# A change to a kernel

A Trainium2 kernel in raw Bass. Each change is traced through the code before it is run; then its result is given, and at the end why.

## The inputs

From the reference program:

~~~python
D_MODEL = 1024
BATCH = 1
SEQ = 256
DEPTH = 2
CTX_LEN = 256
GRID_W = 64
POOL_WIDTH = 512
POOL_WINDOWS = (2, 4, 8, 16)
POOL_GROUPS = len(POOL_WINDOWS)
POOL_GC = POOL_WIDTH // POOL_GROUPS
N_HEADS = 4
HEAD_DIM = 64
V_DIM = 2 * HEAD_DIM
QK_WIDTH = N_HEADS * 2 * HEAD_DIM
ATTN_WIDTH = N_HEADS * V_DIM
MIX_WIDTH = POOL_WIDTH + ATTN_WIDTH
IN_WIDTH = POOL_WIDTH + 2 * QK_WIDTH + ATTN_WIDTH
ROT_AXIS = HEAD_DIM // 2
ROPE_BASE = 10000.0
D_FF = 4 * D_MODEL
Q_BLOCK = 128
N_ADA = 6
EPS = 1e-6
N_EVEN = (DEPTH + 1) // 2
N_ODD = DEPTH // 2
A_HEADS = 8
A_HEAD_DIM = 64
A_WIDTH = A_HEADS * A_HEAD_DIM
MOBA_BLOCK = 256
MOBA_TOPK = 3
Q_CHUNK = 64
ROPE_THETA = 10000.0
B_HEADS = 8
B_HEAD_K = 32
B_HEAD_V = 64
B_KEY_WIDTH = B_HEADS * B_HEAD_K
B_VAL_WIDTH = B_HEADS * B_HEAD_V
GLA_GATE_RANK = 16
GLA_GATE_NORM = 16.0
GLA_CHUNK = 64
MIX_WIDTH_2 = A_WIDTH + B_VAL_WIDTH
EVEN_PROJ = 3 * A_WIDTH + 2 * B_KEY_WIDTH + B_VAL_WIDTH + GLA_GATE_RANK + B_VAL_WIDTH
def setup_inputs(seed=0):
    out = dict(first_inputs(seed))
    for name, value in second_inputs(seed + 1).items():
        if name != "x":
            out[name + "_2"] = value
    return out
def setup_inputs(seed=0):
    import zlib
    import numpy as np
    out = dict(_drawn_inputs(seed))
    spreads = {}
    factors = {'g_mix': 3.302,
     'lam_q2': 2.757,
     'lam_k2': 3.224,
     'g_subln': 4.524,
     'ffn_norm_g_2': 5.909,
     'final_norm_g_2': 22.885,
     'ev_gla_norm_g_2': 3.064,
     'od_b_a_2': 200.0,
     'od_b_x_2': 200.0,
     'od_w_in_2': 26.432,
     'od_conv_w_2': 27.096,
     'od_conv_b_2': 64.0,
     'od_w_a_2': 64.0,
     'od_w_x_2': 64.0,
     'od_lambda_2': 64.0,
     'od_w_out_2': 26.504,
     'ffn_conv_b_2': 3.389}
    for name, (base, spread) in spreads.items():
        noise = np.random.default_rng([zlib.crc32(name.encode()), seed]).standard_normal(out[name].shape)
        drawn = base * np.exp(spread * noise) if base else spread * noise
        out[name] = __import__('jax').numpy.asarray(drawn.astype(out[name].dtype))
    for name, factor in factors.items():
        out[name] = (out[name] * factor).astype(out[name].dtype)
    return out
~~~

## The kernel

This version passes the check below. Parts that the changes do not touch are left out, as marked.

~~~python
import concourse.bass as bass
from concourse import mybir
from contextlib import ExitStack
import math
import numpy as np
F32 = mybir.dt.float32
F32R = mybir.dt.float32r
I32 = mybir.dt.int32
ALU = mybir.AluOpType
ACT = mybir.ActivationFunctionType
AX_X = mybir.AxisListType.X
P = 128
D = 1024
KT = D // P
SEQ = 256
ALLT = 2 * SEQ
# ... lines 17 to 20 left out
N_WOUT = [8, 52]
# ... lines 22 to 60 left out
def build_program(nc, w_stream, w_ada, x_in, vec_in, cst_in, pool_mats, gla_masks, w_pool, w_gk, w_gk2,
                  out):
    ctx = ExitStack()
    with ctx:
        base = (nc.sbuf_base + 31) // 32 * 32
        top = [base]
        def place(name, shape, dt=F32, at=None):
            size = 4
            for d in shape[1:]:
                size *= d
            if at is None:
                at = top[0]
                top[0] += size
            return nc.alloc_sbuf_tensor_at(name, shape, dt, offset=at)
        x = place("x", [P, KT, ALLT])
        h_hi = place("h_hi", [P, KT, ALLT], F32R)
        h_lo = place("h_lo", [P, KT, ALLT], F32R)
        g_base = top[0]
        g_hi = place("g_hi", [P, KT, ALLT], F32R)
        g_lo = place("g_lo", [P, KT, ALLT], F32R)
# ... lines 81 to 85 left out
        acc2 = place("acc2", [P, 2, ALLT])
        a_base = top[0]
        sq = place("sq", [P, 2, 2, ALLT])
# ... lines 89 to 92 left out
        wp = place("wp", [P, 2, 4, P])
# ... lines 94 to 98 left out
        KB = 1024
        ada_r = [place(f"ada_r{i}", [P, KT * CH], at=r_base + 8 * i * KB) for i in range(4)]
        ada_g = [place(f"ada_g{i}", [P, KT * CH], at=g_base + 8 * i * KB) for i in range(4)]
        qT = place("qT", [P, 4, ALLT], at=r_base)
        kT = place("kT", [P, 4, ALLT], at=r_base + 8 * KB)
        v_tok = place("v_tok", [P, 4, 512], at=r_base + 16 * KB)
        u_tok = place("u_tok", [P, 4, 512], at=r_base + 24 * KB)
        h_raw = place("h_raw", [P, 2, ALLT], at=r_base + 18 * KB)
        relu = place("relu", [P, 2, 2, ALLT], at=r_base + 16 * KB)
        relu2 = place("relu2", [P, 2, ALLT], at=r_base + 24 * KB)
# ... lines 109 to 127 left out
        xr = place("xr", [P, KT, SEQ], at=r_base + 8 * KB)
        rg_r = place("rg_r", [P, KT, SEQ], at=r_base + 16 * KB)
        rg_i = place("rg_i", [P, KT, SEQ], at=r_base + 24 * KB)
        prob = place("prob", [P, 2, 2, 512], at=g_base)
        wgt = place("wgt", [P, 2, 512], at=g_base + 8 * KB)
# ... lines 133 to 139 stand in the diff
        y_out = place("y_out", [P, KT, SEQ], at=g_base)
        a_p = place("a_p", [P, 2, 4, SEQ], at=g_base)
        a_pT = place("a_pT", [P, 2, 4, P], at=g_base + 8 * KB)
        a_o = place("a_o", [P, 2, SEQ], at=g_base + 12 * KB)
        attn = place("attn", [P, 4, 2, 2, P], at=g_base)
        attnX = place("attnX", [P, 4, 2, P], at=g_base + 8 * KB)
        dec = place("dec", [P, 2, 2, SEQ], at=g_base + 16 * KB)
        gq = place("gq", [P, 2, 2, SEQ], at=g_base + 24 * KB)
        gk = place("gk", [P, 2, 2, SEQ], at=g_base + 28 * KB)
        b_o = place("b_o", [P, 512], at=g_base + 20 * KB)
        b_sq = place("b_sq", [P, 512], at=g_base + 22 * KB)
        b_raw = place("b_raw", [P, 4, P], at=g_base + 12 * KB)
        gl_e = place("gl_e", [P, 2, SEQ], at=g_base + 12 * KB)
        gl_z = place("gl_z", [P, 2, SEQ], at=g_base + 14 * KB)
        gmask = place("gmask", [P, 8, P], I32, at=a_base)
        xr_hi = place("xr_hi", [P, KT, SEQ], F32R, at=g_base)
        xr_lo = place("xr_lo", [P, KT, SEQ], F32R, at=g_base + 8 * KB)
        rg_a = place("rg_a", [P, KT, SEQ], at=g_base + 16 * KB)
        rg_t = place("rg_t", [P, KT, SEQ], at=g_base + 24 * KB)
        ps = ctx.enter_context(nc.psum_tensor("ps", [P, 8, 512], F32))
# ... lines 160 to 170 left out
        pool_in, glam_in, gk_in = sem("pool_in"), sem("glam_in"), sem("gk_in")
# ... lines 172 to 177 left out
        py_done, py_copied, po_done, po_hi, po_lo = (
            sem("py_done"), sem("py_copied"), sem("po_done"), sem("po_hi"), sem("po_lo"))
        scores, nmax, exps, wgt_ready, wgtT_done, wgtT_copied, pv_done = (
            sem("scores"), sem("nmax"), sem("exps"), sem("wgt_ready"), sem("wgtT_done"), sem("wgtT_copied"),
# ... lines 182 to 208 left out
        def V(name, i=0, n=1):
            return vec[:, VEC[name] + i:VEC[name] + i + n]
        def C(name, n=256):
            return cst[:, CST[name]:CST[name] + n]
        ones, ident, causal = C("ones", P), C("ident", P), C("causal", P)
# ... lines 214 to 217 left out
        S_EPS, S_STD, S_RS, S_MAX, S_Z, S_R, S_NLAM, S_GS = 0, 1, 5, 9, 25, 33, 41, 43
        S_SQRT, S_LE, S_LAMP, S_OSS, S_OSTD, S_ORS = 45, 49, 53, 64, 80, 96
        def sm(c, n=1):
            return small[:, c:c + n]
        S2 = place("small2", [P, 64])
        assert top[0] <= nc.sbuf_usable_end, top[0]
        NORMS = [("mod", 0, 0, ALLT), ("mod", 0, 1, ALLT), ("mod", 1, 0, ALLT), ("mod", 1, 1, SEQ),
# ... lines 225 to 228 left out
        G0 = {"mlp0": 0, "mlp1": 32, "ffn0": 64, "od": 88, "ffn1": 96}
        X_AT = [0, 12, 44, 56, 88, 88, 104, 140, 154, 190]
        MOBA = {("S", 0): 0, ("S", 1): 3, ("S", 2): 6, ("S", 3): 9}
        for _u in range(4):
            MOBA["T", _u], MOBA["V", _u], MOBA["O", _u] = (MOBA["S", _u] + _d for _d in (2, 3, 4))
# ... lines 234 to 239 stand in the diff
        def _(sp):
            sp.dma_start(vec[:, :], vec_in).then_inc(vec_in_s, 16)
            for i in range(ADA_START):
                if i == 4:
                    sp.dma_start(x[:, :, :], x_in).then_inc(x_in_s, 16)
# ... lines 245 to 262 left out
        def _(pool):
            pool.memset(sm(S_EPS), EPS).then_inc(eps_set, 1)
            pool.memset(c_win[:, :, :], 0.0).then_inc(c_zero, 1)
            pool.dma_start(cst[:, :], cst_in).then_inc(cst_in_s, 16)
            for i in range(ADA_WIN):
                pool.wait_ge(ada_done, ADA_START + i - 1 if i >= 2 else 5 + i)
                pool.dma_start(ada_g[i % 2][:, :], w_ada[ADA_START + i]).then_inc(ada_win_in[i % 2], 16)
                if i == 1:
                    pool.wait_ge(ada_done, ADA_START)
                    pool.dma_start(wp[:, :, :, :], w_pool).then_inc(pool_in, 16)
                    pool.dma_start(pmat[:, :, :, :], pool_mats).then_inc(pool_in, 16)
# ... lines 274 to 279 left out
            pool.dma_start(pmat[:, :, :, :], pool_mats).then_inc(pool_in, 16)
# ... lines 281 to 286 left out
        def _(pe):
            mm = nc.tensor.matmul
# ... lines 289 to 294 left out
            def gemm_f(n, hi, lo, cols, ready, at=same, bank=None, free=None, middle=None):
                start_chunk(n, at, free)
                s = n % 2
                bank = 2 * s if bank is None else bank
                for k in range(KT):
                    if k == KT // 2:
                        pe.wait_ge(lo_ready, at(n + 1))
                        if middle is not None:
                            middle()
                    if ready is not None:
                        pe.wait_ge(ready[0], at_of(ready, at)(k + 1))
                    for m in range(2):
                        o = ps[:, bank + m, 0:cols.stop - cols.start]
                        wh, wl = w_hi[:, s, k, m * P:(m + 1) * P], w_lo[:, s, k, m * P:(m + 1) * P]
                        mm(o, wh, hi[:, k, cols], start=(k == 0), stop=False)
                        mm(o, wh, lo[:, k, cols], start=False, stop=False)
                        last = mm(o, wl, hi[:, k, cols], start=False, stop=(k == KT - 1))
                    if k == KT // 2 - 1:
                        last.then_inc(half_used, 1)
                last.then_inc(gemm_done, 1)
            def gemm_f_pair(n, hi, lo, cols, ready, at=same, free=(None, None), early=KT - 2,
                            middle=None):
                def part(n, ks):
                    s = n % 2
                    for k in ks:
                        if k == KT // 2:
                            pe.wait_ge(lo_ready, at(n + 1))
                        if ready is not None:
                            pe.wait_ge(ready[0], at_of(ready, at)(k + 1))
                        for m in range(2):
                            o = ps[:, 2 * s + m, 0:cols.stop - cols.start]
                            wh, wl = w_hi[:, s, k, m * P:(m + 1) * P], w_lo[:, s, k, m * P:(m + 1) * P]
                            mm(o, wh, hi[:, k, cols], start=(k == 0), stop=False)
                            mm(o, wh, lo[:, k, cols], start=False, stop=False)
                            last = mm(o, wl, hi[:, k, cols], start=False, stop=(k == KT - 1))
                        if k == KT // 2 - 1:
                            last.then_inc(half_used, 1)
                    return last
                for c in range(2):
                    start_chunk(n + c, at, free[c])
                    part(n + c, range(early))
                if middle is not None:
                    middle()
                for c in range(2):
                    part(n + c, range(early, KT)).then_inc(gemm_done, 1)
            def gemm_1(n, middle):
# ... lines 341 to 343 left out
                for m in range(2):
                    for k in range(KT):
                        o = ps[:, s, m * SEQ:(m + 1) * SEQ]
                        wh, wl = w_hi[:, s, k, m * P:(m + 1) * P], w_lo[:, s, k, m * P:(m + 1) * P]
                        mm(o, wh, h_hi[:, k, 0:SEQ], start=(k == 0), stop=False)
                        mm(o, wh, h_lo[:, k, 0:SEQ], start=False, stop=False)
                        last = mm(o, wl, h_hi[:, k, 0:SEQ], start=False, stop=(k == KT - 1))
                        if m and k == KT // 2 - 1:
                            last.then_inc(half_used, 1)
                    if m == 0:
                        middle()
# ... lines 355 to 359 left out
            def gemm_t(n, tiles, ready=None, bank=None, free=None, middle=None):
# ... lines 361 to 364 left out
                bank = 2 * s if bank is None else bank
                for i in range(tiles):
                    o = ps[:, bank + i // 2, (i % 2) * CH:(i % 2 + 1) * CH]
                    t = slice(i * P, (i + 1) * P)
                    for k in range(KT):
                        if i == 0 and k == KT // 2:
                            pe.wait_ge(lo_ready, n + 1)
                        mm(o, h_hi[:, k, t], w_hi[:, s, k, :], start=(k == 0), stop=False)
                        mm(o, h_lo[:, k, t], w_hi[:, s, k, :], start=False, stop=False)
                        last = mm(o, h_hi[:, k, t], w_lo[:, s, k, :], start=False, stop=(k == KT - 1))
                        if i == tiles - 1 and k == KT // 2 - 1:
                            last.then_inc(half_used, 1)
                    if i == 0 and middle is not None:
                        middle()
                last.then_inc(gemm_done, 1)
            def ada_chunk(i, group, weights, landed, count):
# ... lines 381 to 383 left out
                for k in range(KT):
                    j = k % 4
                    last = mm(ps[32 * j:32 * j + 32, 7, 0:CH], c_win[:, k, C_ZERO - 2 * i:C_ZERO - 2 * i + 32],
# ... lines 387 to 389 left out
            def ada_columns(group, n, it=None):
                pe.wait_ge(rows_ready, group + 1 if it is None else it + (group + 1))
                pe.wait_ge(ada_ready, group if it is None else it + group)
                for half in range(2):
                    last = mm(ps[:, 6, half * 2 * n:(half + 1) * 2 * n], rows[:, half * P:(half + 1) * P],
                              cst[:, CST["sel"]:CST["sel"] + 2 * n], start=True, stop=True)
                last.then_inc(col_done, 1)
            def norm_sums(k):
# ... lines 398 to 400 left out
                for j in range(nt):
                    for i, part in enumerate((acc2[:, 0], sq[:, 1, 0], sq[:, 1, 1])):
                        last = mm(ps[:, 4, j:j + 1], part[:, j * P:(j + 1) * P], ones[:, 0:1], start=(i == 0), stop=(i == 2))
                last.then_inc(ss_done, 1)
            def norm_broadcast(k):
                nt = NORMS[k][3] // P
                pe.wait_ge(diag_ready, k + 1)
                mm(ps[:, 5, 0:nt * P], ones, diag[:, 0:nt, :], start=True, stop=True).then_inc(rbc_ready, 1)
# ... lines 409 to 442 stand in the diff
                    u, kb = u0 + i, (ALLT - units[i][2]) // P
                    pe.wait_ge(wgt_ready, u + 1)
                    if i:
                        pe.wait_ge(wgtT_copied, u)
                    for b in range(kb):
                        last = nc.tensor.transpose(ps[:, 0, b * P:(b + 1) * P], wgt[:, u % 2, b * P:(b + 1) * P], ident)
                    last.then_inc(wgtT_done, 1)
                def values(i):
                    qt, hd, k0 = units[i]
                    u, kb = u0 + i, (ALLT - k0) // P
                    pe.wait_ge(wgtT_copied, u + 1)
                    if hd == 0 and i >= 4:
                        pe.wait_ge(o_copied, q0 + i // 4)
                    for b in range(kb):
                        last = mm(ps[:, 1, hd * P:(hd + 1) * P], wgtT[:, u % 2, b * P:(b + 1) * P],
                                  v_tok[:, k0 // P + b, hd * P:(hd + 1) * P], start=(b == 0), stop=(b == kb - 1))
                    last.then_inc(pv_done, 1)
# ... lines 460 to 475 stand in the diff
                        outputs(q0 + q)
                    pe.wait_ge(olo_ready, q0 + len(units) // 4)
                pe.wait_ge(o_copied, q0 + len(units) // 4)
                return finish
            pe.wait_ge(c_ready, 1)
            for n in range(ADA_START):
# ... lines 482 to 484 left out
                if n == 1:
                    pe.wait_ge(cst_in_s, 16)
                    pe.wait_ge(lam_prod, 1)
                    mm(ps[:, 0, 0:4], ones, small[:, S_LAMP:S_LAMP + 4], start=True, stop=True).then_inc(lam_sum, 1)
# ... lines 489 to 493 left out
            for l in range(2):
                n0 = N_WIN[l]
                hr = (h_ready, H0[f"win{l}"])
                for c in range(8):
                    n = n0 + c
                    if c < 4:
                        width = ALLT if l == 0 or c >= 2 else SEQ
                        gemm_f(n, h_hi, h_lo, slice(0, width), hr if c == 0 else None)
# ... lines 502 to 504 left out
                        if c in (2, 4, 6):
                            ada_columns(1 + c // 2, 4)
                        for m in range(2):
                            ada_chunk(2 * (c % 2) + m, 2 + c // 2, ada_g[m], ada_win_in[m], 16 * (c + 1))
                if l == 0:
# ... lines 510 to 528 stand in the diff
                    def ada_next(i):
                        if l == 0:
                            ada_chunk(i, it + 6, ada_r[i % 2], ada_mlp_in[i % 2], it * 48 + 16 * (i // 2 + 1))
                    for c in range(8):
                        n = N_MLP[l] + c
                        if c < 4:
                            gemm_f(n, h_hi, h_lo, width, (h_ready, H0[f"mlp{l}"]) if c == 0 else None, at)
                            ada_next(c)
                        elif c == 4:
                            gemm_f_pair(n, g_hi, g_lo, width, (g_ready, G0[f"mlp{l}"], 8, it), at)
                            ada_next(4)
                        elif c > 5:
                            gemm_f(n, g_hi, g_lo, width, None, at)
# ... lines 542 to 547 left out
            def moba(step, u):
                qt, hh, B = u // 2, u % 2, 2 + 3 * (u % 2)
                if step == "S":
# ... lines 551 to 555 left out
                    for j in range(4):
                        r = slice(64 * (j % 2), 64 * (j % 2) + 64)
                        last = mm(ps[:, B + j % 2, j // 2 * SEQ:j // 2 * SEQ + (qt + 1) * P],
                                  aq[r, 2 * hh + j // 2, qt * P:(qt + 1) * P], ak[r, 2 * hh + j // 2, 0:(qt + 1) * P],
                                  start=True, stop=True)
                    last.then_inc(m_scores, 1)
                elif step == "T":
                    pe.wait_ge(m_exp, u + 1)
                    for kb in range(qt + 1):
                        for j in range(4):
                            last = nc.tensor.transpose(ps[:, B + kb, j * P:(j + 1) * P], a_p[:, u % 2, j, kb * P:(kb + 1) * P],
                                                       ident)
                    last.then_inc(m_T, 1)
                elif step == "V":
                    pe.wait_ge(m_Tc, u + 1)
                    for j in range(4):
                        hd = 4 * hh + j
                        for kb in range(qt + 1):
                            last = mm(ps[:, B + 2, j * 64:(j + 1) * 64], a_pT[:, kb, j, :], av[:, kb, hd * 64:(hd + 1) * 64],
                                      start=(kb == 0), stop=(kb == qt))
                    last.then_inc(m_pv, 1)
                else:
                    pe.wait_ge(m_o, u + 1)
                    for i in range(2):
                        last = nc.tensor.transpose(ps[:, B + 2, SEQ + i * P:SEQ + (i + 1) * P], a_o[:, u % 2, i * P:(i + 1) * P],
                                                   ident)
# ... lines 582 to 585 left out
            for c in range(12):
                n = N_EV + c
                if c == 0:
                    gemm_f(n, h_hi, h_lo, slice(0, SEQ), (h_ready, H0["ev"]), bank=2)
                    pe.wait_ge(wgk_lo_ready, 1)
                    for k in range(KT):
                        mm(ps[0:16, 6, 0:SEQ], wgk_hi[:, k, :], h_hi[:, k, 0:SEQ], start=(k == 0), stop=False)
                        mm(ps[0:16, 6, 0:SEQ], wgk_hi[:, k, :], h_lo[:, k, 0:SEQ], start=False, stop=False)
                        last = mm(ps[0:16, 6, 0:SEQ], wgk_lo[:, k, :], h_hi[:, k, 0:SEQ], start=False, stop=(k == KT - 1))
# ... lines 595 to 659 left out
            for w in range(2):
# ... lines 661 to 667 left out
                for b in range(4):
                    for m in range(2):
                        o = ps[:, 4 * (1 - w) + b, m * SEQ:(m + 1) * SEQ]
                        for kk in range(2):
                            k = 2 * b + kk
                            wh, wl = w_hi[:, s, k, m * P:(m + 1) * P], w_lo[:, s, k, m * P:(m + 1) * P]
                            mm(o, wh, xr_hi[:, k, :], start=(kk == 0), stop=False)
                            mm(o, wh, xr_lo[:, k, :], start=False, stop=False)
                            last = mm(o, wl, xr_hi[:, k, :], start=False, stop=(kk == 1))
# ... lines 677 to 679 left out
            for n in N_GATE[1:]:
                if n == N_GATE[2]:
                    pe.wait_ge(sig_i, 2)
                gemm_f(n, h_hi, h_lo, slice(0, SEQ), None)
            gemm_f_pair(N_ODOUT, xr_hi, xr_lo, slice(0, SEQ), (rg_ylo, 0), early=KT // 2)
            for c in (2, 3):
                gemm_f(N_ODOUT + c, xr_hi, xr_lo, slice(0, SEQ), None)
# ... lines 687 to 690 left out
        def _(act):
# ... lines 692 to 695 left out
            def split_hi(n, at=same, it=None, per=0, parts=(0, 1)):
# ... lines 697 to 699 left out
                for part in parts:
# ... lines 701 to 704 left out
                    k = slice(part * KT // 2, (part + 1) * KT // 2)
                    A(w_hi[:, n % 2, k, :].rearrange("p k n -> p (k n)"), w_raw[:, n % 4, k.start * CH:k.stop * CH], ACT.Copy)\
# ... lines 707 to 715 left out
            def norm_root(k):
                w = NORMS[k][3]
                A(sm(S_SQRT), sm(S_EPS), ACT.Sqrt)
                act.wait_ge(ss_done, k + 1)
                A(small[:, S_STD:S_STD + w // P], ps[:, 4, 0:w // P], ACT.Sqrt, bias=sm(S_EPS), scale=1.0 / D)\
# ... lines 721 to 726 left out
            def norm_split(k):
                mode, p1, p2, w = NORMS[k]
                if H_NORM[k] is not None:
                    for t in range(KT):
                        n = KT * H_NORM[k] + t
                        act.wait_ge(norm_raw, n + 1)
                        if mode == "gain":
                            last = A(h_hi[:, t, 0:w], h_raw[:, t % 2, 0:w], ACT.Copy)
                        else:
                            for s in range(w // SEQ):
# ... lines 737 to 755 stand in the diff
                    act.wait_ge(nmax, u + 1)
# ... lines 757 to 763 stand in the diff
                    u, w = u0 + i, ALLT - units[i][2]
                    act.wait_ge(wgtT_done, u + 1)
                    A(wgtT[:, u % 2, 0:w], ps[:, 0, 0:w], ACT.Copy).then_inc(wgtT_copied, 1)
                def copy_o(q):
                    act.wait_ge(pv_done, u0 + 4 * (q - q0 + 1))
                    A(o_raw[:, q - q0, :], ps[:, 1, :], ACT.Copy).then_inc(o_copied, 1)
                def o_squares(q):
                    act.wait_ge(o_copied, q + 1)
                    if q > q0:
                        act.wait_ge(oss_ready, q)
                    A(o_sq[:, :], o_raw[:, q - q0, :], ACT.Square).then_inc(osq_ready, 1)
# ... lines 775 to 791 stand in the diff
                o_squares(q0 + nq - 1)
                A(sm(S_SQRT), sm(S_EPS), ACT.Sqrt)
                act.wait_ge(oss_ready, q0 + nq)
                A(small[:, S_OSTD:S_OSTD + 4 * nq], small[:, S_OSS:S_OSS + 4 * nq], ACT.Sqrt, bias=sm(S_EPS), scale=1.0 / P)\
                    .then_inc(ostd_ready, 1)
                for q in range(nq):
                    out_hi(q0 + q)
# ... lines 799 to 801 left out
            A(c_win[:, :, C_ZERO:C_ZERO + 2], V("c", 0, 16).rearrange("p (k s) -> p k s", s=2), ACT.Silu).then_inc(c_ready, 1)
            act.wait_ge(lam_sum, 1)
            A(sm(S_LE, 4), ps[:, 0, 0:4], ACT.Exp).then_inc(lam_exp, 1)
# ... lines 805 to 807 left out
            norm_root(0)
            split_hi(0)
            split_hi(1, parts=(0,))
            norm_split(0)
            split_hi(1, parts=(1,))
# ... lines 813 to 822 stand in the diff
                    if c < 3:
                        split_hi(n + 2, parts=(1,))
                    squares(2 * l + 1, c, n)
                norm(2 * l + 1, lambda: split_hi(N_MLP[l] + 1, parts=(1,)))
                w = ALLT if l == 0 else SEQ
# ... lines 828 to 858 left out
            def moba(step, u):
                qt, hh, B = u // 2, u % 2, 2 + 3 * (u % 2)
                if step == "S":
                    act.wait_ge(m_max, u + 1)
                    for j in range(4):
                        last = A(a_p[:, u % 2, j, 0:(qt + 1) * P], ps[:, B + j % 2, j // 2 * SEQ:j // 2 * SEQ + (qt + 1) * P],
                                 ACT.Exp, bias=sm(S_MAX + 4 * (u % 2) + 2 * (j % 2) + j // 2), scale=0.125,
                                 accum_out=sm(S_Z + 4 * (u % 2) + j))
                    last.then_inc(m_exp, 1)
                elif step == "T":
# ... lines 869 to 871 left out
                    A(a_pT[:, 0:qt + 1, :, :].rearrange("p k h t -> p k (h t)"), ps[:, B:B + qt + 1, :], ACT.Copy)\
                        .then_inc(m_Tc, 1)
                elif step == "O":
                    act.wait_ge(m_oT, u + 1)
                    t = slice(SEQ + qt * P, SEQ + (qt + 1) * P)
                    A(h_hi[:, 2 * hh:2 * hh + 2, t], ps[:, B + 2, SEQ:2 * SEQ].rearrange("p (i t) -> p i t", i=2), ACT.Copy)\
                        .then_inc(m_hi, 1)
            def decays(lv):
# ... lines 880 to 883 left out
                A(d, d, ACT.Exp, scale=-1.0 / 32).then_inc(l_dec, 1)
            act.wait_ge(gk_in, 32)
            A(wgk_hi[:, :, :], wgk[:, :, :], ACT.Copy).then_inc(wgk_hi_ready, 1)
            for c in range(12):
# ... lines 888 to 892 left out
                if c == 0:
                    act.wait_ge(gk_done, 1)
                    A(gkT[:, :], ps[0:16, 6, 0:SEQ], ACT.Copy).then_inc(gk_copied, 1)
                if c == 2:
# ... lines 897 to 899 left out
                    A(gl_e[:, :, :], gl_e[:, :, :], ACT.Exp, scale=-1.0).then_inc(e_ready, 1)
# ... lines 901 to 917 left out
            for t in range(2):
                act.wait_ge(b_rawr, t + 1)
                A(h_hi[:, 4:8, SEQ + t * P:SEQ + (t + 1) * P], b_raw[:, :, :], ACT.Copy).then_inc(b_hi, 1)
# ... lines 921 to 926 left out
            def ffn(l):
                def body(it, third):
# ... lines 929 to 933 left out
                    for c in range(12):
# ... lines 935 to 941 left out
                        if c < 8:
                            p = c % 2
                            act.wait_ge(gemm_done, at(n + 1))
                            for m in range(2):
                                o = 32 * p + 2 * (c // 2) + m
                                last = A(conv_y[:, p, m, :], ps[:, 2 * (n % 2) + m, 0:SEQ], ACT.Identity,
                                         scale=conv_w[:, o + 16:o + 17], bias=conv_w[:, o + 24:o + 25])
# ... lines 949 to 953 left out
                        if c < 8 and c % 2:
# ... lines 955 to 957 left out
                            A(g_hi[:, c - 1:c + 1, 0:SEQ], ffn_p[:, :, :], ACT.Copy).then_inc(prod_hi, 1)
# ... lines 959 to 963 left out
            A(S2[:, 0:8], V("lam_od", 0, 8), ACT.Abs).then_inc(lam_e, 1)
            act.wait_ge(lam_e, 1)
            A(S2[:, 0:8], S2[:, 0:8], ACT.Exp, scale=-1.0).then_inc(lam_e, 1)
            for c in range(4):
# ... lines 968 to 977 left out
                A(xr_hi[:, 2 * c:2 * c + 2, :], xr[:, 2 * c:2 * c + 2, :], ACT.Copy).then_inc(xc_hi, 1)
# ... lines 979 to 1005 left out
            def y_hi(i):
                act.wait_ge(rg_y, i + 1)
                A(xr_hi[:, RG_TILES[i], :], rg_r[:, RG_TILES[i], :], ACT.Copy).then_inc(rg_yhi, 1)
# ... lines 1009 to 1027 left out
        def _(dve):
            TT, TS, STT, CP = nc.vector.tensor_tensor, nc.vector.tensor_scalar, nc.vector.scalar_tensor_tensor, nc.vector.tensor_copy
# ... lines 1030 to 1052 left out
            def norm_diagonal(k):
# ... lines 1054 to 1057 left out
                TT(diag[:, 0:nt, :], bc(ident, nt), bcl(small[:, S_RS:S_RS + nt], P), ALU.mult).then_inc(diag_ready, 1)
# ... lines 1059 to 1063 left out
            def norm_apply(k):
                mode, p1, p2, w = NORMS[k]
                dve.wait_ge(rbc_ready, k + 1)
                if mode in ("x", "out"):
                    dst, done = (x, x_final) if mode == "x" else (y_out, out_ready)
                    for t in range(KT):
                        STT(dst[:, t, 0:w], x[:, t, 0:w], V(p1, t), ps[:, 5, 0:w], ALU.mult, ALU.mult).then_inc(done, 1)
                    return
                h0 = KT * H_NORM[k]
                def lo(t):
                    dve.wait_ge(norm_hi, h0 + t + 1)
                    if mode == "gain":
                        last = TT(h_lo[:, t, 0:w], h_raw[:, t % 2, 0:w], h_hi[:, t, 0:w].bitcast(F32), ALU.subtract)
                    else:
                        for s in range(w // SEQ):
                            c = slice(s * SEQ, (s + 1) * SEQ)
                            last = STT(h_lo[:, t, c], h_raw[:, t % 2, c], ada[:, p1, 24 * p2 + t, s:s + 1],
                                       h_hi[:, t, c].bitcast(F32), ALU.add, ALU.subtract)
                    last.then_inc(h_ready, 1)
                for t in range(KT):
                    if t >= 2:
                        dve.wait_ge(h_ready, h0 + t - 1)
                    if mode == "gain":
                        STT(h_raw[:, t % 2, 0:w], x[:, t, 0:w], V(p1, t), ps[:, 5, 0:w], ALU.mult, ALU.mult)\
                            .then_inc(norm_raw, 1)
                    else:
                        for s in range(w // SEQ):
                            c = slice(s * SEQ, (s + 1) * SEQ)
                            last = STT(h_raw[:, t % 2, c], x[:, t, c], mod[:, p1, p2, t, s:s + 1], ps[:, 5, c], ALU.mult,
# ... lines 1093 to 1111 left out
            def ada_mod(l, which):
                own.step(TS(mod[:, l, which, :, :], ada[:, l, 8 + 24 * which:16 + 24 * which, :], 1.0, None, ALU.add))
                own.join()
                return TT(mod[:, l, which, :, :], mod[:, l, which, :, :], bcl(V(("g_mix", "g_mlp")[which] + str(l), 0, 8), 2),
                          ALU.mult)
            def rope(dst, c, b, cos, sin, tmp, width, src=None):
# ... lines 1118 to 1120 left out
                for q in range(4):
                    f, t = slice(32 * q, 32 * q + 32), slice(32 * (q ^ 1), 32 * (q ^ 1) + 32)
                    last = TT(tmp[t, :, :], src[f], bc(sin[f, :], 2), ALU.mult)
                if width > SEQ:
                    last = CP(dst[:, 2 * c:2 * c + 2, SEQ:width], ps[:, b:b + 2, SEQ:width])
                return last
            def rope_add(dst, c, tmp, n):
# ... lines 1128 to 1146 stand in the diff
                def weights(i):
                    u, w = u0 + i, ALLT - units[i][2]
                    dve.wait_ge(exps, u + 1)
                    if u:
                        dve.wait_ge(wgt_ready, u)
                    own.step(nc.vector.reciprocal(small[:, S_R:S_R + 2], small[:, S_Z + 2 * (u % 2):S_Z + 2 * (u % 2) + 2]))
                    own.join()
                    own.step(TT(sm(S_R + 1), sm(S_R + 1), sm(S_NLAM + l), ALU.mult))
                    if i >= 2:
                        dve.wait_ge(wgtT_done, u - 1)
                    own.step(TS(wgt[:, u % 2, 0:w], prob[:, u % 2, 0, 0:w], sm(S_R), None, ALU.mult))
                    own.join()
                    STT(wgt[:, u % 2, 0:w], prob[:, u % 2, 1, 0:w], sm(S_R + 1), wgt[:, u % 2, 0:w], ALU.mult, ALU.add)\
                        .then_inc(wgt_ready, 1)
                def o_sums(q):
                    dve.wait_ge(osq_ready, q + 1)
                    c = S_OSS + 4 * (q - q0)
                    nc.vector.tensor_reduce(small[:, c:c + 4], o_sq[:, :].rearrange("p (h d) -> p h d", h=4), AX_X, ALU.add)\
                        .then_inc(oss_ready, 1)
                def normed(q):
                    if q - q0 >= 2:
                        dve.wait_ge(oT_done, q - 1)
                    c = S_ORS + 4 * (q - q0)
                    TT(o_n[:, q % 2, :].rearrange("p (h d) -> p h d", h=4), o_raw[:, q - q0, :].rearrange("p (h d) -> p h d", h=4),
                       bcl(small[:, c:c + 4], P), ALU.mult).then_inc(on_ready, 1)
                def out_lo(q):
# ... lines 1173 to 1190 stand in the diff
                own.join()
                normed(q0)
                for q in range(nq):
                    if q + 1 < nq:
                        normed(q0 + q + 1)
                    out_lo(q0 + q)
            def gated(n, tile0, l, part, at=same):
                dve.wait_ge(gemm_done, at(n + 1))
                for m in range(2):
                    for s in range(2 - l):
                        c = slice(s * SEQ, (s + 1) * SEQ)
                        t = tile0 + m
                        last = STT(x[:, t, c], ps[:, tile0 % 4 + m, c], ada[:, l, part + t, s:s + 1], x[:, t, c],
                                   ALU.mult, ALU.add)
                last.then_inc(psum_free, 1)
            def added(n, tile0, at=same):
                dve.wait_ge(gemm_done, at(n + 1))
                t = slice(tile0, tile0 + 2)
                TT(x[:, t, 0:SEQ], ps[:, 2 * (n % 2):2 * (n % 2) + 2, 0:SEQ], x[:, t, 0:SEQ], ALU.add).then_inc(psum_free, 1)
            dve.wait_ge(vec_in_s, 16)
            for l in range(2):
                last = TT(small[:, S_LAMP + 2 * l:S_LAMP + 2 * l + 2], V(f"lam{l}", 0, 2), V(f"lam{l}", 2, 2), ALU.mult)
            last.then_inc(lam_prod, 1)
            dve.wait_ge(lam_exp, 1)
            for l in range(2):
                own.step(TT(sm(S_NLAM + l), sm(S_LE + 2 * l + 1), sm(S_LE + 2 * l), ALU.subtract))
                own.step(TS(sm(S_GS + l), V(f"g_sub{l}"), 1.0 - LAM_INIT[l], None, ALU.mult))
                own.join()
                own.step(TS(sm(S_NLAM + l), sm(S_NLAM + l), -LAM_INIT[l], None, ALU.add))
# ... lines 1220 to 1234 left out
            for l in range(2):
                cos, sin = C("cos"), C("sin")
                for c in range(8):
# ... lines 1238 to 1241 left out
                    if c < 4:
                        dst = (qT, kT)[c // 2]
                        rope(dst, c % 2, b, cos, sin, rope_tmp, ALLT if l == 0 or c >= 2 else SEQ).then_inc(psum_free, 1)
                        rope_add(dst, c % 2, rope_tmp, n)
                    else:
                        dst = (v_tok, u_tok)[c // 2 - 2]
# ... lines 1248 to 1250 left out
                    split_lo(n + 2, parts=(1,))
                    if l == 0:
                        if c in (2, 4, 6):
                            ada_columns(0, 1 + c // 2, 4, 8 + 4 * c)
                        if c % 2:
# ... lines 1256 to 1265 stand in the diff
                    split_lo(n + 2, parts=(0,))
                    gated(n, 2 * c, l, 16)
                    if c < 3:
                        split_lo(n + 2, parts=(1,))
                    if c:
# ... lines 1271 to 1276 left out
                w = ALLT if l == 0 else SEQ
                per = 8
                def quarter(it, q):
                    def at(n):
                        return n + per * q if it is None else it * per + n
                    for c in range(8):
# ... lines 1283 to 1285 left out
                        if c < 4:
# ... lines 1287 to 1295 left out
                            TT(g_lo[:, 2 * c:2 * c + 2, 0:w], relu2[:, :, 0:w], g_hi[:, 2 * c:2 * c + 2, 0:w].bitcast(F32),
                               ALU.subtract).then_inc(g_ready, 2)
# ... lines 1298 to 1325 left out
            def moba(step, u):
                qt, hh, B, m4 = u // 2, u % 2, 2 + 3 * (u % 2), 4 * (u % 2)
                t = slice(SEQ + qt * P, SEQ + (qt + 1) * P)
                if step == "S":
                    dve.wait_ge(m_scores, u + 1)
                    s4 = ps[:, B:B + 2, :].rearrange("p b (c x) -> p b c x", c=2)
                    for b in range(2):
                        d = s4[:, b, :, qt * P:(qt + 1) * P]
# ... lines 1334 to 1347 left out
                elif step == "O":
                    dve.wait_ge(m_hi, u + 1)
                    TT(h_lo[:, 2 * hh:2 * hh + 2, t], ps[:, B + 2, SEQ:2 * SEQ].rearrange("p (i t) -> p i t", i=2),
                       h_hi[:, 2 * hh:2 * hh + 2, t].bitcast(F32), ALU.subtract).then_inc(m_lo, 1)
# ... lines 1352 to 1365 left out
            TT(wgk_lo[:, :, :], wgk[:, :, :], wgk_hi[:, :, :].bitcast(F32), ALU.subtract).then_inc(wgk_lo_ready, 1)
# ... lines 1367 to 1442 left out
            for t in range(2):
# ... lines 1444 to 1451 left out
                TT(h_lo[:, 4:8, c], b_raw[:, :, :], h_hi[:, 4:8, c].bitcast(F32), ALU.subtract).then_inc(b_lo, 1)
# ... lines 1453 to 1460 left out
            def ffn(l):
                def body(it, third):
# ... lines 1463 to 1471 left out
                    for c in range(12):
# ... lines 1473 to 1494 left out
                        if c < 8 and c % 2:
# ... lines 1496 to 1498 left out
                            TT(g_lo[:, c - 1:c + 1, 0:SEQ], ffn_p[:, :, :], g_hi[:, c - 1:c + 1, 0:SEQ].bitcast(F32),
                               ALU.subtract).then_inc(g_ready, 2)
# ... lines 1501 to 1525 left out
            for c in range(4):
# ... lines 1527 to 1543 left out
                TT(xr_lo[:, t, :], xr[:, t, :], xr_hi[:, t, :].bitcast(F32), ALU.subtract).then_inc(g_ready, 2)
# ... lines 1545 to 1551 left out
            def decay(half):
# ... lines 1553 to 1556 left out
                STT(rg_t[:, t, :], rg_r[:, t, :], 1.0, rg_t[:, t, :], ALU.add, ALU.mult).then_inc(rg_s, 1)
# ... lines 1558 to 1570 left out
            def y_lo(i):
                dve.wait_ge(rg_yhi, i + 1)
                t = RG_TILES[i]
                TT(xr_lo[:, t, :], rg_r[:, t, :], xr_hi[:, t, :].bitcast(F32), ALU.subtract).then_inc(rg_ylo, t.stop - t.start)
# ... lines 1575 to 1727 left out
~~~

## The check

Each version is built for the chip and then run in the instruction-level simulator with its race detector on. The run must end, and the outputs must be finite and agree with the reference within bounds. A version can fail by a data race, a semaphore race, a deadlock, NaN or inf, wrong values, a read of memory that it has not written, or a refusal by the build. The simulator fills memory that was never written with NaN and refuses most reads of bytes that still belong to an earlier tile.

## Change 1, to the kernel above

~~~diff
--- before.py
+++ after.py
@@ -133,7 +133,7 @@
         wgtT = place("wgtT", [P, 2, 512], at=g_base + 12 * KB)
         o_sq = place("o_sq", [P, 512], at=g_base + 16 * KB)
         o_n = place("o_n", [P, 2, 512], at=g_base + 18 * KB)
-        o_raw = place("o_raw", [P, 4, 512], at=g_base + 24 * KB)
+        o_raw = place("o_raw", [P, 4, 512], at=a_base)
         rope_tmp = place("rope_tmp", [P, 2, SEQ], at=g_base + 20 * KB)
         pool_y = place("pool_y", [P, 2, SEQ], at=g_base + 22 * KB)
         pmat = place("pmat", [P, 2, 4, SEQ], at=g_base + 24 * KB)
@@ -234,6 +234,9 @@
         def moba_steps(c, end):
             slot = 2 * (c - 6) + 2 + end if c >= 6 else c - 4 if end else None
             return sorted((step for step, at in MOBA.items() if at == slot), key=lambda step: step[1])
+        UNITS = [[(qt, hd, 0 if qt < 2 else SEQ) for qt in range(4) for hd in range(4)],
+                 [(qt, hd, 0) for qt in range(2) for hd in range(4)]]
+        POOLS = [[(g, s) for g in range(4) for s in range(2)], [(g, 0) for g in range(4)]]
         RG_TILES = [slice(0, 4), slice(4, 6), slice(6, 8)]
         block = ctx.enter_context(nc.Block())
         @block.sync
@@ -409,34 +412,27 @@
             def norm(k):
                 norm_sums(k)
                 norm_broadcast(k)
-            def pooling(streams, m0, bank):
-                def mix_out(m, g):
-                    pe.wait_ge(py_copied, m + 1)
-                    if m - m0 >= 2:
-                        pe.wait_ge(po_lo, m - 1)
-                    mm(ps[:, bank + m % 2, 0:SEQ], wp[:, m0 // 8, g, :], pool_y[:, m % 2, :], start=True, stop=True)\
-                        .then_inc(po_done, 1)
-                todo = [(g, s) for g in range(4) for s in range(streams)]
-                for i, (g, s) in enumerate(todo):
-                    m = m0 + i
-                    if i >= 2:
-                        pe.wait_ge(py_copied, m - 1)
-                    for t in range(2):
-                        last = mm(ps[:, m % 2, 0:SEQ], u_tok[:, 2 * s + t, g * P:(g + 1) * P], pmat[:, t, g, :],
-                                  start=(t == 0), stop=(t == 1))
-                    last.then_inc(py_done, 1)
-                    if i:
-                        mix_out(m - 1, todo[i - 1][0])
-                mix_out(m0 + len(todo) - 1, todo[-1][0])
-            def attention(units, u0, q0, pool):
+            def pool_mean(m, g, s):
+                if m:
+                    pe.wait_ge(py_copied, m)
+                for t in range(2):
+                    last = mm(ps[:, 6, 0:SEQ], u_tok[:, 2 * s + t, g * P:(g + 1) * P], pmat[:, t, g, :],
+                              start=(t == 0), stop=(t == 1))
+                last.then_inc(py_done, 1)
+            def pool_mix(m, g, s):
+                pe.wait_ge(py_copied, m + 1)
+                if m:
+                    pe.wait_ge(po_lo, m)
+                mm(ps[:, 7, 0:SEQ], wp[:, m // 8, g, :], pool_y[:, m % 2, :], start=True, stop=True).then_inc(po_done, 1)
+            def attention(units, u0, q0, pools, m0):
                 def score(i):
                     qt, hd, k0 = units[i]
                     u = u0 + i
-                    if i >= 3:
-                        pe.wait_ge(exps, u - 2)
+                    if i >= 2:
+                        pe.wait_ge(exps, u - 1)
                     for a in range(2):
                         r = slice(64 * a, 64 * a + 64)
-                        last = mm(ps[:, 2 + 2 * (u % 3) + a, 0:ALLT - k0], qT[r, hd, qt * P:(qt + 1) * P],
+                        last = mm(ps[:, 2 + 2 * (u % 2) + a, 0:ALLT - k0], qT[r, hd, qt * P:(qt + 1) * P],
                                   kT[r, hd, k0:ALLT], start=True, stop=True)
                     last.then_inc(scores, 1)
                 def transposes(i):
@@ -460,16 +456,19 @@
                 def outputs(q):
                     pe.wait_ge(on_ready, q + 1)
                     for hd in range(4):
-                        last = nc.tensor.transpose(ps[:, 2 + q - q0, hd * P:(hd + 1) * P], o_n[:, q % 2, hd * P:(hd + 1) * P], ident)
+                        last = nc.tensor.transpose(ps[:, 4 + q - q0, hd * P:(hd + 1) * P], o_n[:, q % 2, hd * P:(hd + 1) * P], ident)
                     last.then_inc(oT_done, 1)
                 score(0)
                 score(1)
-                pool()
-                score(2)
                 for i in range(len(units)):
+                    m = m0 + i // 2
+                    if i % 2 == 0:
+                        pool_mean(m, *pools[i // 2])
+                    if i + 2 < len(units):
+                        score(i + 2)
                     transposes(i)
-                    if i + 3 < len(units):
-                        score(i + 3)
+                    if i % 2:
+                        pool_mix(m, *pools[i // 2])
                     values(i)
                 def finish():
                     for q in range(len(units) // 4):
@@ -510,19 +509,13 @@
                     ada_columns(5, 4)
                 pe.wait_ge(psum_free, n0 + 8)
                 pe.wait_ge(ada_ready, 6 + 4 * l)
-                def pool():
-                    pe.wait_ge(pool_in, 32 + 16 * l)
-                    pooling(2 - l, 8 * l, (6, 2)[l])
-                    pe.wait_ge(po_lo, 8 + 4 * l)
-                if l == 0:
-                    finish = attention([(qt, hd, 0 if qt < 2 else SEQ) for qt in range(4) for hd in range(4)], 0, 0, pool)
-                else:
-                    finish = attention([(qt, hd, 0) for qt in range(2) for hd in range(4)], 16, 4, pool)
-                for c in range(4):
-                    n = N_WOUT[l] + c
-                    gemm_f(n, h_hi, h_lo, slice(0, ALLT if l == 0 else SEQ), None, middle=finish if c == 0 else None)
+                pe.wait_ge(pool_in, 32 + 16 * l)
+                finish = attention(UNITS[l], 16 * l, 4 * l, POOLS[l], 8 * l)
+                width = slice(0, ALLT if l == 0 else SEQ)
+                gemm_f_pair(N_WOUT[l], h_hi, h_lo, width, None, early=KT // 2, middle=finish)
+                for c in (2, 3):
+                    gemm_f(N_WOUT[l] + c, h_hi, h_lo, width, None)
                 norm(2 * l + 1)
-                width = slice(0, ALLT if l == 0 else SEQ)
                 with pe.Fori(0, 4) as it:
                     def at(n):
                         return it * 8 + n
@@ -737,19 +730,12 @@
                                 c = slice(s * SEQ, (s + 1) * SEQ)
                                 last = A(h_hi[:, t, c], h_raw[:, t % 2, c], ACT.Identity, bias=ada[:, p1, 24 * p2 + t, s:s + 1])
                         last.then_inc(norm_hi, 1)
-            def pooling(streams, m0, l):
-                todo = [(g, s) for g in range(4) for s in range(streams)]
-                def scaled(m, g, s):
-                    act.wait_ge(po_done, m + 1)
-                    A(h_hi[:, g, s * SEQ:(s + 1) * SEQ], ps[:, (6, 2)[l] + m % 2, 0:SEQ], ACT.Copy, scale=V(f"s_pool{l}", g))\
-                        .then_inc(po_hi, 1)
-                for i, (g, s) in enumerate(todo):
-                    m = m0 + i
-                    act.wait_ge(py_done, m + 1)
-                    A(pool_y[:, m % 2, :], ps[:, m % 2, 0:SEQ], ACT.Copy).then_inc(py_copied, 1)
-                    if i:
-                        scaled(m - 1, *todo[i - 1])
-                scaled(m0 + len(todo) - 1, *todo[-1])
+            def pool_mean(m):
+                act.wait_ge(py_done, m + 1)
+                A(pool_y[:, m % 2, :], ps[:, 6, 0:SEQ], ACT.Copy).then_inc(py_copied, 1)
+            def pool_scaled(m, l, g, s):
+                act.wait_ge(po_done, m + 1)
+                A(h_hi[:, g, s * SEQ:(s + 1) * SEQ], ps[:, 7, 0:SEQ], ACT.Copy, scale=V(f"s_pool{l}", g)).then_inc(po_hi, 1)
             def attention(units, u0, q0, l):
                 def exponentials(i):
                     u, w = u0 + i, ALLT - units[i][2]
@@ -757,7 +743,7 @@
                     if i >= 2:
                         act.wait_ge(wgt_ready, u - 1)
                     for a in range(2):
-                        last = A(prob[:, u % 2, a, 0:w], ps[:, 2 + 2 * (u % 3) + a, 0:w], ACT.Exp,
+                        last = A(prob[:, u % 2, a, 0:w], ps[:, 2 + 2 * (u % 2) + a, 0:w], ACT.Exp,
                                  bias=sm(S_MAX + 2 * (u % 4) + a), scale=0.125, accum_out=sm(S_Z + 2 * (u % 2) + a))
                     last.then_inc(exps, 1)
                 def copyT(i):
@@ -775,17 +761,21 @@
                 def out_hi(q):
                     act.wait_ge(oT_done, q + 1)
                     qt = units[4 * (q - q0)][0]
-                    A(h_hi[:, 4:8, qt * P:(qt + 1) * P], ps[:, 2 + q - q0, :].rearrange("p (h t) -> p h t", h=4), ACT.Copy,
+                    A(h_hi[:, 4:8, qt * P:(qt + 1) * P], ps[:, 4 + q - q0, :].rearrange("p (h t) -> p h t", h=4), ACT.Copy,
                       scale=small[:, S_GS + l:S_GS + l + 1]).then_inc(ohi_ready, 1)
                 nq = len(units) // 4
                 exponentials(0)
-                pooling(2 - l, 8 * l, l)
                 for i in range(len(units)):
+                    m = 8 * l + i // 2
+                    if i % 2 == 0:
+                        pool_mean(m)
                     if i + 1 < len(units):
                         exponentials(i + 1)
                     if i >= 4 and i % 4 == 0:
                         copy_o(q0 + i // 4 - 1)
                     copyT(i)
+                    if i % 2:
+                        pool_scaled(m, l, *POOLS[l][i // 2])
                     if i >= 4 and i % 4 == 0:
                         o_squares(q0 + i // 4 - 1)
                 copy_o(q0 + nq - 1)
@@ -813,10 +803,7 @@
             for l in range(2):
                 for n in range(N_WIN[l], N_WIN[l] + 8):
                     split_hi(n + 2)
-                if l == 0:
-                    attention([(qt, hd, 0 if qt < 2 else SEQ) for qt in range(4) for hd in range(4)], 0, 0, l)
-                else:
-                    attention([(qt, hd, 0) for qt in range(2) for hd in range(4)], 16, 4, l)
+                attention(UNITS[l], 16 * l, 4 * l, l)
                 for c in range(4):
                     n = N_WOUT[l] + c
                     split_hi(n + 2, parts=(0,))
@@ -1128,19 +1115,16 @@
                 dve.wait_ge(psum_free, n + 1)
                 d = dst[:, 2 * c:2 * c + 2, 0:SEQ]
                 own.step(TT(d, d, tmp[:, :, :], ALU.add))
-            def pooling(streams, m0, l):
-                todo = [(g, s) for g in range(4) for s in range(streams)]
-                for i, (g, s) in enumerate(todo):
-                    m = m0 + i
-                    dve.wait_ge(po_hi, m + 1)
-                    c = slice(s * SEQ, (s + 1) * SEQ)
-                    STT(h_lo[:, g, c], ps[:, (6, 2)[l] + m % 2, 0:SEQ], V(f"s_pool{l}", g), h_hi[:, g, c].bitcast(F32),
-                        ALU.mult, ALU.subtract).then_inc(po_lo, 1)
+            def pool_lo(m, l, g, s):
+                dve.wait_ge(po_hi, m + 1)
+                c = slice(s * SEQ, (s + 1) * SEQ)
+                STT(h_lo[:, g, c], ps[:, 7, 0:SEQ], V(f"s_pool{l}", g), h_hi[:, g, c].bitcast(F32), ALU.mult, ALU.subtract)\
+                    .then_inc(po_lo, 1)
             def attention(units, u0, q0, l):
                 def maxima(i):
                     u, k0 = u0 + i, units[i][2]
                     dve.wait_ge(scores, u + 1)
-                    b, c = 2 + 2 * (u % 3), S_MAX + 2 * (u % 4)
+                    b, c = 2 + 2 * (u % 2), S_MAX + 2 * (u % 4)
                     own.step(nc.vector.tensor_reduce(small[:, c:c + 2], ps[:, b:b + 2, 0:ALLT - k0], AX_X, ALU.max))
                     own.join()
                     TS(small[:, c:c + 2], small[:, c:c + 2], -0.125, None, ALU.mult).then_inc(nmax, 1)
@@ -1173,18 +1157,20 @@
                     dve.wait_ge(ohi_ready, q + 1)
                     qt = units[4 * (q - q0)][0]
                     t = slice(qt * P, (qt + 1) * P)
-                    STT(h_lo[:, 4:8, t], ps[:, 2 + q - q0, :].rearrange("p (h t) -> p h t", h=4), sm(S_GS + l),
+                    STT(h_lo[:, 4:8, t], ps[:, 4 + q - q0, :].rearrange("p (h t) -> p h t", h=4), sm(S_GS + l),
                         h_hi[:, 4:8, t].bitcast(F32), ALU.mult, ALU.subtract).then_inc(olo_ready, 1)
                 nq = len(units) // 4
                 maxima(0)
                 maxima(1)
-                pooling(2 - l, 8 * l, l)
                 for i in range(len(units)):
                     weights(i)
                     if i + 2 < len(units):
                         maxima(i + 2)
+                    if i and i % 2 == 0:
+                        pool_lo(8 * l + i // 2 - 1, l, *POOLS[l][i // 2 - 1])
                     if i >= 4 and i % 4 == 1:
                         o_sums(q0 + i // 4 - 1)
+                pool_lo(8 * l + len(units) // 2 - 1, l, *POOLS[l][-1])
                 o_sums(q0 + nq - 1)
                 dve.wait_ge(ostd_ready, l + 1)
                 own.step(nc.vector.reciprocal(small[:, S_ORS:S_ORS + 4 * nq], small[:, S_OSTD:S_OSTD + 4 * nq]))
@@ -1256,10 +1242,7 @@
                             ada_rows(ADA_START + 2 * (c + 1))
                 if l == 0:
                     ada_columns(0, 5, 4, 40)
-                if l == 0:
-                    attention([(qt, hd, 0 if qt < 2 else SEQ) for qt in range(4) for hd in range(4)], 0, 0, l)
-                else:
-                    attention([(qt, hd, 0) for qt in range(2) for hd in range(4)], 16, 4, l)
+                attention(UNITS[l], 16 * l, 4 * l, l)
                 dve.wait_ge(ada_ready, 6 + 4 * l)
                 for c in range(4):
                     n = N_WOUT[l] + c
~~~

### Trace

1. Hunks in order.
 - `o_raw` moves from `g_base + 24 * KB` to `a_base`, where `sq` lies.
 - `UNITS` and `POOLS` are new lists.
 - PE: `pooling` splits into `pool_mean` (bank 6) and `pool_mix` (bank 7). Scores go from three bank pairs to two (2-3 and 4-5). `outputs` moves to banks 4 to 7. Pooling is threaded into the unit loop.
 - PE caller: the `pool` closure goes, and with it `pe.wait_ge(po_lo, 8 + 4 * l)`. The first two wout chunks become `gemm_f_pair(..., None, early=KT // 2, middle=finish)`.
 - ACT: `pool_mean` and `pool_scaled` use banks 6 and 7, score banks go mod 2, and `out_hi` reads bank `4 + q - q0`.
 - DVE: `pool_lo` reads bank 7, `maxima` goes mod 2, `out_lo` moves to bank 4 up, and `pool_lo` is threaded with one trailing call.

2. `o_raw` placement. `[P, 4, 512]` fp32 is 8 KiB, and `sq` `[P, 2, 2, 512]` is 8 KiB, so the overlay fits exactly. In the old place it shared bytes with `pmat` (8 KiB), which pooling now reads throughout attention, so a move was needed. Does `sq` live during attention? PE reads it in `norm_sums` before the h tiles exist, and those feed the win chunks ahead of any `pv_done`. The next use is `squares(2 * l + 1, c, n)`, after the wout gemm of each chunk. That gemm completes only after `finish`, whose outputs need `on_ready`, which `normed` raises after reading `o_raw`. The order holds. Neighbours in g: `o_n` is 18 to 22 KiB, `pool_y` 22 to 24, `pmat` 24 to 32; none of these overlap.

3. Score banks. `score(i)` with `i >= 2` waits `exps, u - 1`, meaning unit u-2 is exponentiated. Unit 2 writes banks 2 and 3 after `exps` 1. That `exps` follows `nmax` 1, so `maxima(0)` has also read them. Unit 15 uses banks 4 and 5 after `exps` 14, which covers unit 13. In layer 1, u=16 uses 2 and 3, u=17 uses 4 and 5, after `psum_free` and `ada_ready`. No clash is found.

4. Is there a cycle among the engines? Trip 0: PE issues scores 0 and 1, then `pool_mean(0)` with no wait, then `score(2)` on `exps` 1. ACT does `exponentials(0)`, waits `py_done` 1, then `exponentials(1)` on `nmax` 2. DVE does `maxima(0)`, `maxima(1)`, `weights(0)`, then `maxima(2)` on `scores` 3. All can advance.
 Trip 1: PE transposes on `wgt_ready` 2, then `pool_mix(0)` on `py_copied` 1, then `values(1)`. ACT copies the transposes and then waits `po_done` 1.
 Trip 2: PE `pool_mean(1)` waits `py_copied` 1, and DVE issues `pool_lo(0)` on `po_hi` 1 after `weights(2)` and `maxima(4)`.
 Trip 3: PE `pool_mix(1)` waits `po_lo` 1. DVE passes that without needing a later PE step.
 Last trip, i=15: `pool_mix(7)` waits `po_lo` 7, raised by DVE's `pool_lo(6)` in trip 14. Its `po_hi` 7 comes from ACT in trip 13. It finishes.

5. `pool_y` and banks 6 and 7. `pool_mean(m)` on PE waits `py_copied` m, so ACT has read bank 6. ACT rewrites `pool_y[m % 2]` after `pool_scaled(m - 1)` waited `po_done` m, which covers the reader m-2. `pool_mix(m)` waits `po_lo` m, and that follows `po_hi` m, so both readers of bank 7 are through. For m=8, the tests `po_lo` 8 and `py_copied` 8 look at layer 0's counts, which is right.

6. Who waits for the last `po_lo`? In the old code `pool()` ended with `pe.wait_ge(po_lo, 8 + 4 * l)`. In the new code the only PE wait on it is `if m: pe.wait_ge(po_lo, m)` inside `pool_mix`. The greatest values are 7 in layer 0 (m=7) and 11 in layer 1 (m=11). The final increments, 8 and 12, have no waiter there.
 `pool_lo(7)` writes `h_lo[:, g, c]` with `POOLS[0][7]` = (3, 1): `h_lo[:, 3, 256:512]`. In layer 1 `POOLS[1][3]` = (3, 0): `h_lo[:, 3, 0:256]`.

7. Who reads those bytes first? `gemm_f_pair(N_WOUT[l], h_hi, h_lo, width, None, early=KT // 2, middle=finish)` runs `part(n + c, range(early))`, k = 0 to 3, before `middle()`. At k=3, `mm(o, wh, lo[:, k, cols], ...)` reads `h_lo[:, 3, 0:512]` in layer 0. `ready` is None, so no wait on data is made in `part`. `lo_ready` is tested only at `k == KT // 2`, which is k=4, after `finish`. `on_ready` and `olo_ready` are inside `finish`, hence also too late.

8. Could another wait order it transitively? Before the pair, PE's last waits are `wgtT_copied` 16 in `values(15)` and `o_copied` 4 on leaving `attention`. `wgtT_copied` 16 follows `wgt_ready` 16, which DVE raises in `weights(15)`; the trailing `pool_lo` is issued after that. `o_copied` 4 comes from ACT's `copy_o(3)`, which waits only `pv_done`. ACT reaches it after `pool_scaled(7)`, but ACT does not wait for DVE's `po_lo`. The latest `oss_ready` wait ACT has made by then is in `o_squares(2)` at i=12, also before `pool_lo(7)`. So nothing printed carries the completion of `pool_lo(7)` to PE.
 `start_chunk` is left out (lines 289 to 294). It serves both chunks of the pair and takes only `n`, `at` and `free`; `free` is (None, None) here. The split calls for chunks 8 and 9 occur during the win loop (`split_hi(n + 2)`, `split_lo(n + 2, ...)` with n up to 7), so weight waits for those chunks can be met before attention ends.

9. Does timing or queue order make it safe? The overview in the Trainium skill says the engines are independent processors ordered only through semaphores. After `po_hi` 8, DVE runs `pool_lo(7)` while ACT runs `copy_o(3)` and PE then goes through k=0, 1, 2. The write probably lands first in time, so values may well come out right, but no semaphore orders the DVE write against the PE read. A race detector looks for exactly that pair.

10. The remaining places. The pair's banks are 0 to 3 (`2 * s`, both `N_WOUT` values even). Bank 1 is covered by `o_copied`, bank 0 by `wgtT_copied`, and 2-3 by `exps`. `outputs` writes banks 4 to 7, disjoint from the pair. Bank 7 at q=3 was last read by `pool_lo(7)`. PE waits `on_ready` 4, raised by a later DVE instruction after `own.join()`, though whether the join covers `pool_lo`, which is not wrapped in `own.step`, is not printed. The `h_hi[:, 3, 256:512]` read at k=3 rests on `o_copied` following `po_hi` on ACT, whose queue the Trainium skill calls strict FIFO. A wait on `po_lo` would have covered it too.

11. Weighing. The bank rotation, the interleave and the new `o_raw` place hold as traced. The fault is the dropped final `po_lo` wait: `h_lo[:, 3]`, written by the trailing `pool_lo`, is read by PE at k=3 of the early half with nothing printed between them, in both layers. Layer 0 meets it first. A deadlock is not seen, and wrong values are less likely than a reported race. The forecast is a data race between DVE and PE on `h_lo`.

Verdict before the run: it fails with a data race (chance of passing: 10 in 100).

### Result

The version failed with a data race.

~~~text
RaceCondition: Single-core race (core 0)
READ(h_lo_51) without proper synchronization with prior op WRITE(h_lo_51) which is DVE instruction #224, but this READ is only synchronized with DVE instructions through #223.
Prior Instruction I-9082 : DVE TensorScalarPtr wait:S[po_hi]>=8 out=[dt.float32r@h_lo_51_set+1792:[[4096, 128], [1, 256]]] in=[dt.float32@ps_set+3584:[[4096, 128], [1, 256]], dt.float32@vec_61_set+35:[[664, 128], [1, 1]], dt.float32@h_hi_50_set+1792:[[4096, 128], [1, 256]]] op0=AluOpType.mult reverse0=False op1=AluOpType.subtract reverse1=False apply_transpose=False is_tensor_scalar_addr=False is_scalar_tensor_tensor=True is_tensor_tensor_scan=False negate_second_output=False  update:S[po_lo]++1
Current Instruction I-1443 :  PE Matmult out=[dt.float32@ps_set:[[4096, 128], [1, 512]]] in=[dt.float32r@h_lo_51_set+1536:[[4096, 128], [1, 512]], dt.float32r@w_hi_55_set+768:[[4096, 128], [1, 128]]] start_tensor_calc=False stop_tensor_calc=False tile_size=(128, 128) tile_position=(0, 0) 
~~~

## Trying a fix

Steps 6 to 8 found this fault: PE I-1443 reads h_lo_51 at +1536 with w_hi at +768 (k=3), unordered after DVE I-9082, the write at +1792 that follows po_hi 8. PE needs po_lo 8 + 4 * l before the early half, in both layers.

~~~diff
--- before.py
+++ after.py
@@ -512,4 +512,5 @@
                 pe.wait_ge(pool_in, 32 + 16 * l)
                 finish = attention(UNITS[l], 16 * l, 4 * l, POOLS[l], 8 * l)
+                pe.wait_ge(po_lo, 8 + 4 * l)
                 width = slice(0, ALLT if l == 0 else SEQ)
                 gemm_f_pair(N_WOUT[l], h_hi, h_lo, width, None, early=KT // 2, middle=finish)
~~~

The wait covers the last h_lo pool write before k=3, and through po_hi also the h_hi write and the last reads of bank 7. The trailing pool_lo needs only po_hi, which needs po_done from the last pool_mix, already issued by PE, so no cycle forms and the counts reach 8 and 12. The remaining risk is a fault that the first race hid, in the left-out start_chunk or in the sq overlay. Chance of passing: 84 in 100.

The patched version passed the check.

The run confirms that the added wait clears the race and that the counts 8 and 12 are met without deadlock; the patched version was not run on a chip. It cures the fault, since PE waits for the writer's own increment. It gives up only the overlap of the last `pool_lo` with the early half of the first two wout chunks. The left-out `start_chunk` and the `sq` overlay raised no fault.

## Why change 1 failed

The rule is the Trainium skill's overview: the engines run in parallel and are ordered only through semaphores, and unsynced access to the same memory is a real hazard. Before the change, the `pool` closure's closing `pe.wait_ge(po_lo, 8 + 4 * l)`, made before `score(2)`, protected these reads. A chip could therefore read stale `h_lo`; the failing version was not run on one.

The trace in hindsight. The forecast was right. Steps 6 to 8 decided it: the dropped `po_lo` wait, the early k=3 read, and no transitive order.

Step 6 is false in "The final increments, 8 and 12, have no waiter there": `pool_mix(8)` in layer 1 waits `po_lo` 8, as step 5 says, though too late. Only 12 has none there.

Step 10 is false in "2-3 by `exps`": in layer 0 PE's last `exps` wait is 14, covering unit 13. Unit 14's banks are covered by `wgt_ready`, which follows `exps`.

Step 8's weight timing rests on left-out `start_chunk` and `N_WIN`; step 9's "probably lands first" is a guess. The `h_hi` read at k=3 precedes the reported read and was not flagged. The bank 7 doubt of step 10 is closed in the patched version by the added wait.

To carry over. When a producer loop is interleaved and its closing wait removed, compare the highest semaphore value still waited for with the producer's last increment, then check whether the consumer's first read, here ahead of `middle()`, comes before any wait covering it.
